# A change to a kernel

A Trainium2 kernel in raw Bass. Each change is traced through the code before it is run; then its result is given, and at the end why.

## The inputs

From the reference program:

~~~python
D_MODEL = 1024
BATCH = 1
SEQ = 256
DEPTH = 1
POOL_WIDTH = D_MODEL // 2
POOL_WINDOWS = (2, 4, 8, 16)
POOL_GROUPS = len(POOL_WINDOWS)
POOL_GROUP_DIM = POOL_WIDTH // POOL_GROUPS
HEAD_DIM = 64
ATTN_WIDTH = D_MODEL - POOL_WIDTH
ATTN_HEADS = ATTN_WIDTH // HEAD_DIM
MIX_WIDTH = POOL_WIDTH + ATTN_WIDTH
MOBA_BLOCK = 256
MOBA_TOPK = 3
Q_CHUNK = 128
ROPE_THETA = 10000.0
MEM_LEN = 256
XATTN_HEADS = 4
XATTN_HEAD_DIM = D_MODEL // XATTN_HEADS
D_FF = 2816
CONV_WIDTH = 3
EPS = 1e-6
GRID_W = 64
CTX_LEN = 256
N_HEADS = 6
QK_NOPE_DIM = 128
QK_ROPE_DIM = 64
V_HEAD_DIM = 128
Q_LORA_RANK = 384
KV_LORA_RANK = 256
MLA_WIDTH = N_HEADS * V_HEAD_DIM
FOURIER_GROUPS = 4
FOURIER_GROUP_DIM = 64
FOURIER_WIDTH = FOURIER_GROUPS * FOURIER_GROUP_DIM
MIX_WIDTH_2 = MLA_WIDTH + FOURIER_WIDTH
IN_PROJ_WIDTH = FOURIER_WIDTH + Q_LORA_RANK + KV_LORA_RANK + QK_ROPE_DIM
ROPE_BASE = 10000.0
Q_BLOCK = 128
N_EXPERTS = 32
TOP_K = 4
D_FF_2 = 1024
SWIGLU_LIMIT = 7.0
RMS_EPS = 1e-6
def setup_inputs(seed=0):
    out = dict(first_inputs(seed))
    for name, value in second_inputs(seed + 1).items():
        if name != "x":
            out[name + "_2"] = value
    return out
def setup_inputs(seed=0):
    import zlib
    import numpy as np
    out = dict(_drawn_inputs(seed))
    spreads = {}
    factors = {'q_norm_g': 2.785,
     'norm_xattn_g': 3.32,
     'xq_norm_g': 3.2,
     'conv_b': 4.195,
     'b_mod_2': 2.775,
     'norm_attn_pre_2': 3.139,
     'norm_attn_post_2': 3.244,
     'norm_ffn_post_2': 5.172,
     'norm_q_lat_2': 7.01,
     'norm_kv_lat_2': 5.187,
     'b_router_2': 3.148,
     'b_gate_2': 8.0,
     'b_up_2': 8.0,
     'b_down_2': 8.0}
    for name, (base, spread) in spreads.items():
        noise = np.random.default_rng([zlib.crc32(name.encode()), seed]).standard_normal(out[name].shape)
        drawn = base * np.exp(spread * noise) if base else spread * noise
        out[name] = __import__('jax').numpy.asarray(drawn.astype(out[name].dtype))
    for name, factor in factors.items():
        out[name] = (out[name] * factor).astype(out[name].dtype)
    return out
~~~

## The kernel

This version passes the check below. Parts that the changes do not touch are left out, as marked.

~~~python
import concourse.bass as bass
import numpy as np
from concourse import mybir
from contextlib import ExitStack
D, T, P = 1024, 256, 128
DC = D // P
RING = 12
TILES = 16
HEADS, HEAD = 8, 64
XHEADS, XHEAD = 4, 256
FF = 2816
FF_CHUNKS = FF // P
LHEADS, NOPE, ROPE, VDIM = 6, 128, 64, 128
QLAT, KVLAT, FOUR = 384, 256, 256
EXPERTS, TOPK = 32, 4
SLOTS = 64
PART = 4
ITEM_CHUNKS = 3 * PART
# ... lines 19 to 23 left out
EXPERT_CHUNKS = ITEM_CHUNKS * EXPERTS
# ... lines 25 to 27 left out
STASHED = range(2 * PART + (AHEAD - 1) * ITEM_CHUNKS, 2 * PART + (AHEAD - 1) * ITEM_CHUNKS + STASH)
DOUBLE = 20
FIXED = OPENING + 1
ORDER = list(range(EXPERTS - 1, -1, -1))
ORDER.insert(AHEAD, ORDER.pop(OPENING))
# ... lines 33 to 45 stand in the diff
    return at - (STASH if at < LATE.start else BESIDE)
def expert_at(place):
# ... lines 48 to 54 stand in the diff
    + ["s4", "s5", "s6", "s7", "vx10", "vx11", "o0", "o1", "t4", "t5", "t6", "t7"]
    + ["o2", "o3", "wo0", "wo1", "wo2", "wo3"]
    + ["xq0", "xn_sum", "xq1", "xq2", "xqs0", "xq3", "xqs1"]
    + ["ct0", "ct1", "co0", "co1", "ct2", "ct3", "co2", "co3"]
# ... lines 59 to 63 left out
    + [n for h in range(0, LHEADS, 2) for n in
       [f"at{h}0", f"at{h + 1}0", f"at{h}1", f"at{h + 1}1", f"ao{h}"] + ([f"ao{h + 1}"] if h + 2 < LHEADS else [])]
    + ["xt0", "xt1", "xt2", "xt3", f"ao{LHEADS - 1}"]
    + ["w2o0", "w2o1", "w2o2", "yt0", "yt1", "w2o3", "yt2", "yt3", "gt"]
# ... lines 68 to 74 stand in the diff
FF_FIRST = len(STREAM)
FF_STREAM = 3 * (FF_CHUNKS // 2)
STREAM += [None] * FF_STREAM
FF_AFTER = len(STREAM)
STREAM += (
    ["xkv", "xrq", "xql", "xfo"]
    + ["kn1", "kn5", "qn2", "qn2"] + ["w2o2", "w2o2", "w2o3", "w2o3"]
# ... lines 82 to 88 stand in the diff
MOD_ROUNDS, MOD_N = 3, 2 * D
def mod_steps(n):
# ... lines 91 to 97 stand in the diff
MODULATED = ["n"]
TABLE = {}
for _name, _n in (("causal", 384), ("blocks", 128), ("turn1", 128), ("cos1", 256), ("sin1", 256),
                  ("ident", 128), ("turn2", 128), ("inverse", 64), ("iota", 128),
# ... lines 102 to 106 left out
for _name, _n in (("mem_g", 8), ("mix_g", 8), ("xattn_g", 8), ("ffn_g", 8), ("apre", 8),
                  ("apost", 8), ("fpre", 8), ("fpost", 8), ("pool_scale", 4), ("q_g", 1),
                  ("k_g", 1), ("xq_g", 2), ("xk_g", 2), ("qlat_g", 3), ("kvlat_g", 2),
# ... lines 110 to 112 left out
PARAM_N = sum(n for _, n in PARAM.values())
def build_program(nc, x_in, mem_in, ctx_in, front_w, gate_w, up_w, down_w, table_in, param_in,
# ... lines 115 to 118 left out
    MUL, ADD, SUB = ALU.mult, ALU.add, ALU.subtract
    stack = ExitStack()
    with stack:
        def sb(name, shape, dtype=F32):
            return stack.enter_context(nc.sbuf_tensor(name, shape, dtype))
        def sem(name):
            return stack.enter_context(nc.semaphore(name))
        ring = sb("ring", [P, RING, TILES * P])
        X = sb("residual", [P, DC, T])
        H = sb("normed", [P, DC, T])
        CT = sb("context_slab", [P, DC, T])
        SQ = sb("squares", [P, DC, T])
        M = sb("memory_slab", [P, DC, T])
        KX = sb("cross_keys_slab", [P, DC, T])
        VX = sb("cross_values_slab", [P, DC, T])
        BIG = sb("big_slab", [P, 3 * DC, T])
        PR = sb("probs_slab", [P, 4, 512])
        PT = sb("probs_turned_slab", [P, DC, T])
        MIX = sb("mixed_slab", [P, DC, T])
        HOLD = sb("held_slab", [P, DC, T])
        tab = sb("tab", [P, TABLE_N])
        par = sb("par", [P, PARAM_N])
# ... lines 141 to 148 left out
        ones = sb("ones", [P, P])
# ... lines 150 to 162 left out
        def param(name, i=0, n=None):
            at, size = PARAM[name]
            return par[:, at + i:at + i + (n or 1)]
        ident = const("ident")
        QK, TMP, U, V = BIG[:, 0:8, :], BIG[:, 8:16, :], BIG[:, 16:20, :], BIG[:, 20:24, :]
# ... lines 168 to 174 left out
        KVL = M[:, 3:7, :].rearrange("p (c t) n -> p c (t n)", c=2)
# ... lines 176 to 229 left out
        stash = [flat(s, i, DC) for s, i in ((HOLD, 0), (M, 0), (VX, 0), (KX, 0), (BIG, 0), (PT, 0),
                                             (BIG, DC), (BIG, 2 * DC))]
        late_slab = stash[3:7]
        mod_w = [flat(s, 0, DC) for s in (HOLD, M, KX, PT)]
        mod_sum = [[flat(BIG, 2 * DC, DC), flat(MIX, 0, DC)], [flat(MIX2, 0, DC)], [flat(BIG, 2 * DC, DC)]]
# ... lines 235 to 256 left out
        s_in = {n: sem(f"loaded_{n}") for n in
                ("x0", "x1", "x2", "x3", "mem", "ctx", "tab", "par", "pool", "dft", "moe_tables", "moe_bias", "wr",
# ... lines 259 to 265 left out
        mod_here = [sem(f"modulation_here{i}") for i in range(4)]
        s_mod_sum = sem("first_modulation_summed")
        s_mod_turned = sem("first_modulation_turned")
        s_mod_taken = sem("first_modulation_taken")
# ... lines 270 to 275 stand in the diff
        s_h = sem("normed_ready")
        s_wide_h = sem("wide_normed_ready")
        s_rs = sem("times_rstd_ready")
        s_mod_h = sem("modulated_ready")
# ... lines 280 to 346 left out
        def slot_bank(name):
            return bank[NUMBER[name] % 4]
        def full(eng, name):
            eng.wait_ge(product_done, NUMBER[name] + 1)
        def read(eng, name):
            eng.wait_ge(evacuated[NUMBER[name] % 4], NUMBER[name] // 4 + 1)
        def evac(eng, ins, name):
            ins.then_inc(evacuated[NUMBER[name] % 4], 1)
            read(eng, name)
        def squared(eng, stage):
            eng.wait_ge(s_sq, SQUARES.index(stage) + 1)
        def squared_pair(eng, stage, j):
            eng.wait_ge(s_wide_sq, WIDE_SQUARES.index(stage) * 4 + j + 1)
        def summed(eng, stage):
            eng.wait_ge(s_sum, SUMMED.index(stage) + 1)
# ... lines 362 to 371 left out
        def over(ap, n):
            return ap.unsqueeze(1).broadcast_to([ap.shape[0], n, ap.shape[1]])
        def pair(ap):
            return ap.rearrange("p (c n) -> p c n", c=2)
        ff_conv = [[BIG[:, 4 * h + i, :] for i in range(4)] for h in range(2)]
        ff_act = [BIG[:, 8 + i, :] for i in range(4)]
# ... lines 378 to 387 stand in the diff
                if q < 2:
                    sp.wait_ge(s_ff_up, q + 1)
                elif q == FF_STREAM - 1 or (q - 2) % 3 == 2:
                    sp.wait_ge(s_ff_down, (q - 2) // 3 + 1)
                else:
                    sp.wait_ge(s_ff_up, 2 + 2 * ((q - 2) // 3) + (q - 2) % 3 + 1)
            for n in range(FRONT):
                if n >= RING:
                    before = n - RING
                    if STREAM[before] is None:
                        ff_released(before - FF_FIRST)
# ... lines 399 to 405 stand in the diff
            def load_pair(w, e, p, r):
                slot = slot_of(r)
                sp.dma_start(ring[:, slot:slot + 2, :], w[e, p].rearrange("p (c n) -> p c n", c=2))\
                    .then_inc(expert_here[slot], 16)
            def load_one(to, w, e, c, here):
                at = (c % 2) * TILES * P
                sp.dma_start(to, w[e, c // 2][:, at:at + TILES * P]).then_inc(here, 16)
# ... lines 413 to 418 left out
            def pair_at(at, w, e, p):
                r = ring_turn(at)
                if r < RING:
                    full(sp, front_in(slot_of(r)))
                    full(sp, front_in(slot_of(r + 1)))
                else:
                    sp.wait_ge(s_chunk, in_turn[r - RING] + 2)
# ... lines 426 to 431 left out
            for i, at in enumerate(STASHED):
                if i == 0:
                    sp.wait_ge(s_mod, mod_steps(MOD_ROUNDS * DC))
                elif i == 1:
                    full(sp, "qn2")
                elif i == 2:
                    sp.wait_ge(s_rot, 7)
                elif i == 3:
                    sp.wait_ge(s_scored, 2 * LHEADS)
                elif i == 5:
                    full(sp, f"ao{LHEADS - 1}")
                load_one(stash[i], (gate_w, up_w)[i // PART], expert_at(AHEAD), i % PART, stash_here[i])
            load_opening(range(RING - 4, len(opening)))
            sp.wait_ge(s_order, 1)
            def ordered(place):
                return sp.value_load(order_i[0:1, bass.ds(place, 1)], min_val=0, max_val=EXPERTS - 1)
            def load_place(place, now, before, held=None):
                for part, (w, e) in enumerate(((gate_w, now), (up_w, now), (down_w, before))):
                    for p in range(2):
                        at = 2 * PART + (place - 1) * ITEM_CHUNKS + part * PART + 2 * p
                        if at not in STASHED and at not in LATE:
                            pair_at(at, w, e, p)
                    if held is not None and part == 0:
                        sp.wait_ge(s_chunk, STASHED.stop)
                        for c in range(len(LATE)):
                            load_one(late_slab[c], gate_w, held, c, late_here[c])
            def load_places(first, end, beside):
                with sp.Fori(first, end) as at:
                    now, before = ordered(at), ordered(at - 1)
                    for part, (w, e) in enumerate(((gate_w, now), (up_w, now), (down_w, before))):
                        for p in range(2):
                            c = 2 * PART + part * PART + 2 * p
                            sp.wait_ge(s_chunk, (at - 1) * ITEM_CHUNKS + (c + 2 - RING))
                            load_pair(w, e, p, c - beside)
            load_places(OPENING, AHEAD, 0)
            for place in (AHEAD, AHEAD + 1):
                load_place(place, ordered(place), ordered(place - 1))
            load_places(AHEAD + 2, DOUBLE + 2, STASH)
            load_place(DOUBLE + 2, ordered(DOUBLE + 2), ordered(DOUBLE + 1), ordered(HELD))
# ... lines 471 to 476 stand in the diff
            load_pair(down_w, last, 0, r)
            for c in (2, 3):
                sp.wait_ge(s_chunk, EXPERT_CHUNKS - PART + c - RING + 1)
                load_one(ring[:, slot_of(r + c), :], down_w, last, c, expert_here[slot_of(r + c)])
            sp.wait_ge(s_router, 3)
            n = sp.value_load(n_extra[0:1, 0:1], min_val=0, max_val=EXTRA_MAX)
            with sp.If(n > 0):
                with sp.Fori(0, n) as i:
                    e = sp.value_load(extra_e[0:1, bass.ds(i, 1)], min_val=0, max_val=EXPERTS - 1)
                    for part, w in enumerate((gate_w, up_w, down_w)):
                        for p in range(2):
                            at = PART * part + 2 * p
                            sp.wait_ge(s_chunk, i * ITEM_CHUNKS + (EXPERT_CHUNKS + at + 2 - RING))
                            load_pair(w, e, p, EXPERT_CHUNKS + at - BESIDE)
            for j in range(4):
                t, half = divmod(j, 2)
                sp.wait_ge(s_final, j + 1)
                sp.dma_start(out[t, :, half * HALF:(half + 1) * HALF],
                             UTOK[:, t, half * HALF:(half + 1) * HALF]).then_inc(s_out, 16)
# ... lines 496 to 503 stand in the diff
                pool.dma_start(mod_w[n % 4], mod_w_in[n]).then_inc(mod_here[n % 4], 16)
            full(pool, "vx11")
            load_mod(0)
# ... lines 507 to 509 left out
            full(pool, "co3")
            load_mod(3)
            pool.dma_start(DFT[:, 0:5, :], dft_in[:, 0:5, :]).then_inc(s_in["dft"], 16)
            pool.dma_start(DFT[:, 6:8, :], dft_in[:, 5:7, :]).then_inc(s_in["dft"], 16)
            pool.dma_start(DFT[:, 5, :], fourier_w_in).then_inc(s_in["dft"], 16)
            pool.dma_start(router_w, router_w_in).then_inc(s_in["wr"], 16)
            pool.dma_start(router_b, router_b_in.partition_broadcast(P)).then_inc(s_in["wr"], 16)
# ... lines 517 to 526 left out
            full(pool, f"at{LHEADS - 1}1")
            pool.dma_start(mix_gain, rows[0].partition_broadcast(P)).then_inc(s_in["mix_gain"], 16)
            full(pool, "w2o3")
            pool.dma_start(b_down, b_down_in).then_inc(s_in["moe_tables"], 16)
            pool.wait_ge(s_lg, 2)
            pool.dma_start(b_gate, b_gate_in).then_inc(s_in["moe_bias"], 16)
            pool.dma_start(b_up, b_up_in).then_inc(s_in["moe_bias"], 16)
            pool.wait_ge(s_chunk, 2 * PART + 1)
            pool.dma_start(out_gain, rows[1].partition_broadcast(P)).then_inc(s_in["out_gain"], 16)
            pool.wait_ge(s_in["out_gain"], 16)
            pool.wait_ge(s_in["wr"], 32)
            pool.wait_ge(s_in["moe_tables"], 16)
            pool.wait_ge(s_in["moe_bias"], 32)
        @block.tensor
        def _(pe):
            turn = [0]
            def begin(name):
                assert PRODUCTS[turn[0]] == name, (PRODUCTS[turn[0]], name)
                if turn[0] >= 4:
                    read(pe, PRODUCTS[turn[0] - 4])
                turn[0] += 1
                return slot_bank(name)
# ... lines 549 to 557 left out
            def project(name, first, k_chunks, moving, m_chunks=2, width=T, ready=None):
                o = begin(name)
                for m in range(m_chunks):
                    for k in range(k_chunks):
                        if ready and m == 0:
                            ready(k)
                        mm = pe.matmul(o[:, m * width:(m + 1) * width], tile(first + m * k_chunks + k),
                                       moving(k), start=(k == 0), stop=(k == k_chunks - 1))
                end(mm)
            def keep_warm(n, idle=None):
                for _ in range(n):
                    pe.matmul((idle or bank[7])[:, 0:P], ones[:, :], ones[:, :], start=True, stop=True)
            def sum_squares(name, of, ready):
                o = begin(name)
                for k in range(DC):
                    ready(k)
                    mm = pe.matmul(o[:, 0:T], ones[:, :], of[:, k, :], start=(k == 0), stop=(k == DC - 1))
# ... lines 575 to 577 left out
            def sum_added(o, of, chunks, stage):
                summed(pe, stage)
                for k in range(chunks):
                    mm = pe.matmul(o[:, 0:T], ones[:, :], of[:, k, :], start=(k == 0), stop=(k == chunks - 1))
                end(mm)
# ... lines 583 to 591 left out
            def turn_modulation(r, to):
                if r == 0:
                    pe.wait_ge(s_mod_read, 1)
                else:
                    read(pe, f"mods{r}")
                for j in range(4):
                    mm = pe.transpose(to[:, j * P:(j + 1) * P], mod_n[r][:, j * P:(j + 1) * P], ident)
# ... lines 599 to 613 stand in the diff
                    mm = pe.matmul(o[:, :], H[:, k, t * P:(t + 1) * P],
                                   tile(FIRST_CHUNK["v"] * TILES + 4 * k, 4),
                                   start=(k == 0), stop=(k == DC - 1))
                end(mm)
            sum_added(begin("ctx_sum"), VX, 1, "ctx")
            pe.wait_ge(s_in["tab"], 16)
            for i, name in enumerate(("qs0", "qs1", "ks0", "ks1")):
                squared(pe, name[0] + name[2])
                o = begin(name)
                end(pe.matmul(o[:, :], const("blocks"), SQ[:, 2 * i:2 * i + 2, :], start=True, stop=True))
            pe.wait_ge(s_pooled, 1)
            pe.wait_ge(s_in["pool"], 16)
            for j in range(2):
                o = begin(f"pm{j}")
                for g in range(2):
                    mm = pe.matmul(o[:, g * T:(g + 1) * T], pool_w[:, 2 * j + g, :],
                                   MIX[:, 4 + 2 * j + g, :], start=True, stop=True)
                end(mm)
            def head_sums(name, j, stage):
                o = begin(name)
                summed(pe, stage)
                end(pe.matmul(o[:, :], ones[:, :], SQ[:, 4 * j:4 * j + 4:2, :], start=True, stop=True))
            normed_stage(pe, "mem")
            for j in range(4):
                project(f"kx{j}", (FIRST_CHUNK["kx"] + j) * TILES, DC, lambda k: M[:, k, :])
                if j == 1:
                    for i, name in enumerate(("qr0", "qr1", "kr0", "kr1")):
                        normed_stage(pe, name[0] + name[2])
                        o = begin(name)
                        end(pe.matmul(o[:, :], const("turn1"), QK[:, 2 * i:2 * i + 2, :],
                                      start=True, stop=True))
            head_sums("kxs0", 0, "kx0")
            head_sums("kxs1", 1, "kx1")
            def cross_values(half, t):
                first = FIRST_CHUNK["vx1" if half else "vx"] * TILES
                o = begin(f"vx{half}{t}")
# ... lines 650 to 661 left out
            def turn_probs(h):
                pe.wait_ge(s_soft, h + 1)
                o = begin(f"t{h}")
# ... lines 665 to 668 left out
            def attend(j):
                o = begin(f"o{j}")
# ... lines 671 to 695 left out
                turn_probs(h)
            attend(2)
            attend(3)
            for j in range(4):
# ... lines 700 to 713 stand in the diff
                        ready=(lambda k: normed_chunk(pe, "xn", k)) if j == 0 else None)
                if j == 0:
                    summed(pe, "xn")
                    o = begin("xn_sum")
                    for t in range(2):
                        for c in range(2):
                            mm = pe.matmul(o[:, t:t + 1], SQ[:, c, t * P:(t + 1) * P], ones[:, 0:1],
# ... lines 721 to 724 left out
            def cross_scores(h):
                normed_stage(pe, "kx1")
                read(pe, f"xq{h}")
                for t in range(2):
                    for c in range(2):
                        mm = pe.matmul(cross_bank[h][:, t * T:(t + 1) * T],
                                       QK[:, 2 * h + c, t * P:(t + 1) * P],
                                       KX[:, 2 * h + c, :], start=(c == 0), stop=(c == 1))
                mm.then_inc(s_cross_scored, 1)
            def turn_cross(h):
                pe.wait_ge(s_soft, HEADS + h + 1)
                o = begin(f"ct{h}")
# ... lines 737 to 741 left out
            def cross_attend(h):
                o = begin(f"co{h}")
# ... lines 744 to 763 left out
            for j in range(4):
                project(f"xo{j}", (FIRST_CHUNK["xo"] + j) * TILES, DC, lambda k: MIX[:, k, :],
                        ready=(lambda k: read(pe, f"co{k // 2}")) if j == 0 else None)
# ... lines 767 to 865 left out
            pe.wait_ge(s_in["dft"], 48)
# ... lines 867 to 1001 left out
            pe.wait_ge(s_in["wr"], 32)
# ... lines 1003 to 1043 left out
            pe.matmul(counts_at, ones[:, :], picked[:, 1, :], start=False, stop=True).then_inc(s_rk, 1)
            def sum_base():
# ... lines 1046 to 1052 left out
                pe.wait_ge(s_in["moe_tables"], 16)
# ... lines 1054 to 1120 left out
            def expert(e, m, turns, first, next_pair, here=None, combined=None, later=False):
                if m == 0:
                    pe.wait_ge(s_xs, here * 2)
                expert_product(bank_gate, member(m), range(4), first, turns)
                if combined is not None:
                    combine(combined)
                pe.wait_ge(s_up_n, e)
                expert_product(bank_up, member(m), range(2), first + PART, turns)
                pe.wait_ge(s_gate_n, e + 1)
                pe.wait_ge(s_up_b, e)
                turn_blocks(gate_n, s_gate_t)
                expert_product(bank_up, member(m), range(2, 4), first + PART, turns)
                pe.wait_ge(s_weighted, e)
                turn_weights()
                if next_pair is not None:
                    gather(next_pair, lambda: pe.wait_ge(s_gate_b, e + 1))
                    pe.wait_ge(s_xs, next_pair * 4 + 2)
                pe.wait_ge(s_ea, e)
                expert_product(bank_down, activated(1 - m), range(2), first + 2 * PART, turns)
                pe.wait_ge(s_up_n, e + 1)
                pe.wait_ge(s_gate_b, e + 1)
                if next_pair is not None:
                    pe.wait_ge(s_xs, next_pair * 4 + 4)
                turn_blocks(up_n, s_up_t)
                expert_product(bank_down, activated(1 - m), range(2, 4), first + 2 * PART, turns)
                if later:
                    pe.wait_ge(s_gtev, e)
                else:
                    combine(e)
# ... lines 1150 to 1182 left out
            def chunk_of(e):
                return 2 * PART + (e - 1) * ITEM_CHUNKS
# ... lines 1185 to 1226 left out
            for e in (1, 2):
                expert(e, e % 2, None, chunk_of(e), e // 2 + 1 if e % 2 else None, e + 2,
                       e - 1 if e > 1 else None, True)
            with pe.Fori(1, AHEAD // 2 - 1) as g:
                expert(g * 2 + 1, 1, g * 2, 2 * PART, g + 1, None, g * 2, True)
                expert(g * 2 + 2, 0, g * 2, 2 * PART + ITEM_CHUNKS, None, g * 2 + 4, g * 2 + 1, True)
            for e in (AHEAD - 1, AHEAD):
                expert(e, e % 2, None, chunk_of(e), e // 2 + 1 if e % 2 else None, e + 2, e - 1, True)
            with pe.Fori(AHEAD // 2, DOUBLE // 2 - 1) as g:
                expert(g * 2 + 1, 1, g * 2, 2 * PART - STASH, g + 1, None, g * 2, True)
                expert(g * 2 + 2, 0, g * 2, 2 * PART + ITEM_CHUNKS - STASH, None, g * 2 + 4, g * 2 + 1, True)
            expert(DOUBLE - 1, 1, None, chunk_of(DOUBLE - 1), DOUBLE // 2, None, DOUBLE - 2)
            double_expert(DOUBLE)
            expert_after_double(DOUBLE + 1)
            with pe.Fori(0, (HELD - DOUBLE) // 2 - 1) as g:
                expert(g * 2 + DOUBLE + 2, 1, g * 2 + DOUBLE + 1, 2 * PART - STASH,
                       g + DOUBLE // 2 + 2, None, None, True)
# ... lines 1244 to 1250 stand in the diff
            expert_product(bank_up, activated(0), range(1), EXPERT_CHUNKS - PART, None)
            combine(EXPERTS - 1)
            expert_product(bank_up, activated(0), range(1, 4), EXPERT_CHUNKS - PART, None)
            combine(EXPERTS, GT_last)
            pe.wait_ge(s_router, 3)
            n = pe.value_load(n_extra[0:1, 0:1], min_val=0, max_val=EXTRA_MAX)
            with pe.If(n > 0):
                with pe.Fori(0, n) as i:
# ... lines 1259 to 1263 left out
                    expert_product(bank_gate, member(0), range(4), EXPERT_CHUNKS - BESIDE, i)
                    expert_product(bank_up, member(0), range(2), EXPERT_CHUNKS - BESIDE + PART, i)
# ... lines 1266 to 1269 left out
                    expert_product(bank_up, member(0), range(2, 4), EXPERT_CHUNKS - BESIDE + PART, i)
# ... lines 1271 to 1273 left out
                    keep_warm(11, bank_up)
                    pe.wait_ge(s_ea, item + 1)
                    expert_product(bank_down, activated(0), range(4), EXPERT_CHUNKS - BESIDE + 2 * PART, i)
                    keep_warm(3, bank_up)
# ... lines 1278 to 1280 left out
        def _(act):
            n_act, n_sq = [0], [0]
            def step(ins):
                ins.then_inc(s_act, 1)
                n_act[0] += 1
                act.wait_ge(s_act, n_act[0])
# ... lines 1287 to 1294 left out
            def gained_squares(ready, to, gain, done):
                for j in range(4):
                    ready(j)
                    for c in (2 * j, 2 * j + 1):
                        act.activation(to[:, c, :], X[:, c, :], ACT.Copy, scale=param(gain, c)).then_inc(done, 1)
                    act.activation(SQ[:, 2 * j:2 * j + 2, :], X[:, 2 * j:2 * j + 2, :], ACT.Square)\
# ... lines 1301 to 1307 left out
            def root(name, out_, in_, scale):
                full(act, name)
                evac(act, act.activation(out_, in_, ACT.Sqrt, bias=eps[:, 0:1], scale=scale), name)
            def square_and_copy(name, sq, to, in_):
                full(act, name)
                squares(sq, in_)
                evac(act, act.activation(to, in_, ACT.Copy), name)
            def load_table(function):
                act.activation(stats[:, 80:81], eps[:, 0:1], function)
            def copy_out(name, to, in_):
                full(act, name)
                evac(act, act.activation(to, in_, ACT.Copy), name)
            act.wait_ge(s_dve, 2)
            load_table(ACT.Sqrt)
            wide_squares(lambda j: act.wait_ge(s_in[f"x{j}"], 16), to=H)
            root("x_sum", MIX[:, 0, :], slot_bank("x_sum")[:, 0:T], 1.0 / D)
            act.wait_ge(s_in["mem"], 16)
            squares(PT[:, :, :], M[:, :, :])
            act.wait_ge(s_in["par"], 16)
            act.activation(param("c", 0, 16), param("c", 0, 16), ACT.Silu).then_inc(s_silu_c, 1)
            for i, name in enumerate(("q0", "q1", "k0", "k1")):
                square_and_copy(name, SQ[:, 2 * i:2 * i + 2, :], QK[:, 2 * i:2 * i + 2, :],
                                pair(slot_bank(name)))
# ... lines 1331 to 1339 stand in the diff
            for i, name in enumerate(("qs0", "qs1", "ks0", "ks1")):
                root(name, SQ[:, 2 * i:2 * i + 2, :], pair(slot_bank(name)), 1.0 / HEAD)
            normed_stage(act, "k1")
            for j in range(4):
                square_and_copy(f"kx{j}", SQ[:, 2 * j:2 * j + 2, :], KX[:, 2 * j:2 * j + 2, :],
                                pair(slot_bank(f"kx{j}")))
            for j in range(2):
                root(f"kxs{j}", SQ[:, 4 * j:4 * j + 2, :], pair(slot_bank(f"kxs{j}")), 1.0 / XHEAD)
            def cross_values(half, t):
                copy_out(f"vx{half}{t}", VXt[:, t, half * 512:(half + 1) * 512],
                         slot_bank(f"vx{half}{t}")[:, :])
# ... lines 1351 to 1365 left out
            for h in range(4):
                copy_out(f"t{h}", PTu[:, h % 4, 0:3 * P], slot_bank(f"t{h}")[:, 0:3 * P])
# ... lines 1368 to 1371 left out
            for j in (0, 1):
                copy_out(f"o{j}", MIX[:, 4 + j, :], slot_bank(f"o{j}")[:, 0:T])
            for h in range(4, 8):
                copy_out(f"t{h}", PTu[:, h % 4, 0:3 * P], slot_bank(f"t{h}")[:, 0:3 * P])
            for j in (2, 3):
                copy_out(f"o{j}", MIX[:, 4 + j, :], slot_bank(f"o{j}")[:, 0:T])
# ... lines 1378 to 1575 left out
            def expert(e, next_pair):
                gate_and_up(e, e * ITEM_CHUNKS, e * ITEM_CHUNKS + PART)
                if next_pair is not None:
                    tokens(next_pair)
                down(e * ITEM_CHUNKS + 2 * PART)
            def double_expert(e):
                act.wait_ge(s_chunk, e * ITEM_CHUNKS)
                act.activation(wide_gate_n[:, 0:HALF], bank_gate[:, :], ACT.Copy)
                act.activation(wide_gate_n[:, HALF:D], bank_up[:, :], ACT.Copy).then_inc(s_gate_n, 1)
                act.wait_ge(s_chunk, e * ITEM_CHUNKS + PART)
# ... lines 1586 to 1591 left out
            def expert_after_double(e):
                gate_and_up(e, e * ITEM_CHUNKS, e * ITEM_CHUNKS + PART)
                act.wait_ge(s_chunk, e * ITEM_CHUNKS + 2 * PART)
# ... lines 1595 to 1627 left out
        def _(dve):
            n_dve, n_h, n_soft, n_rot = [0], [0], [0], [0]
            def step(ins, to=s_dve, n=n_dve):
                ins.then_inc(to, 1)
                n[0] += 1
                dve.wait_ge(to, n[0])
# ... lines 1634 to 1660 left out
            def add_heads(j):
                dve.tensor_tensor(SQ[:, 4 * j:4 * j + 4:2, :], SQ[:, 4 * j:4 * j + 4:2, :],
                                  SQ[:, 4 * j + 1:4 * j + 4:2, :], ADD).then_inc(s_sum, 1)
            def add_products(names, stage, between=None):
                for j, name in enumerate(names):
                    full(dve, name)
                    evac(dve, dve.tensor_tensor(X[:, 2 * j:2 * j + 2, :], pair(slot_bank(name)),
                                                X[:, 2 * j:2 * j + 2, :], ADD), name)
# ... lines 1669 to 1672 left out
            def taken(r, of):
                n = MOD_N // P
                return dve.tensor_tensor(mod[:, r * n:(r + 1) * n, :],
                                         of[:, :].rearrange("p (m v) -> p m v", v=32)[:, :, 0:2],
                                         bcast(param("b_mod", r * n, n), 2), ADD)
            def take_mod(r):
                full(dve, f"modt{r}")
                evac(dve, taken(r, slot_bank(f"modt{r}")), f"modt{r}")
            def modulate(r, k):
# ... lines 1682 to 1686 left out
                for v, to in enumerate(mod_sum[r]):
                    c = param("c", 2 * k + v)
# ... lines 1689 to 1694 left out
            def fold(gain_at, gain, i, v, plus_one, done=None):
                m = mod[:, i * DC:(i + 1) * DC, v]
                if plus_one:
                    step(dve.scalar_tensor_tensor(out=gains[:, gain_at, :], in0=m, scalar=1.0,
                                                  in1=param(gain, 0, DC), op0=ADD, op1=MUL))
                else:
                    ins = dve.tensor_tensor(gains[:, gain_at, :], m, param(gain, 0, DC), MUL)
                    step(ins, done or s_dve, n_gains if done else n_dve)
# ... lines 1703 to 1714 stand in the diff
            step(dve.reciprocal(MIX[:, 1, :], MIX[:, 1, :]))
            dve.wait_ge(s_in["mem"], 16)
            scale_all(M, M, lambda c: param("mem_g", c), MIX[:, 1, :], DC)
            dve.wait_ge(s_in["tab"], 16)
            squared(dve, "ctx")
            halve(VX, "ctx")
            read(dve, "u0")
            read(dve, "u1")
            A, B = TMP[:, 0:4, :], TMP[:, 4:8, :]
            for src, dst, g, w in ((U, A, 0, 1), (A, B, 1, 2), (B, A, 2, 4), (A, B, 3, 8)):
                step(dve.tensor_copy(dst[:, g:4, 0:w], src[:, g:4, 0:w]))
                step(dve.tensor_tensor(dst[:, g:4, w:T], src[:, g:4, w:T], src[:, g:4, 0:T - w], ADD))
            for g in range(4):
                s = (A, B)[g % 2]
                inv = const("inverse")[:, 16 * g:16 * g + 16]
                pooled = MIX[:, 4 + g, :]
                step(dve.tensor_tensor(pooled[:, 0:16], s[:, g, 0:16], inv, MUL))
                step(dve.tensor_tensor(pooled[:, 0:16], pooled[:, 0:16], U[:, g, 0:16], SUB))
                ins = dve.scalar_tensor_tensor(out=pooled[:, 16:T], in0=s[:, g, 16:T],
                                               scalar=1.0 / 2 ** (g + 1), in1=U[:, g, 16:T],
# ... lines 1735 to 1739 left out
            for i, name in enumerate(("qs0", "qs1", "ks0", "ks1")):
# ... lines 1741 to 1743 left out
                qk = QK[:, 2 * i:2 * i + 2, :]
                normed(dve.scalar_tensor_tensor(out=qk, in0=qk, scalar=param("q_g" if i < 2 else "k_g"),
                                                in1=rs, op0=MUL, op1=MUL))
            for j in range(2):
                full(dve, f"pm{j}")
                for g in range(2):
                    ins = dve.tensor_scalar(MIX[:, 2 * j + g, :],
                                            slot_bank(f"pm{j}")[:, g * T:(g + 1) * T],
                                            param("pool_scale", 2 * j + g), None, MUL)
# ... lines 1753 to 1791 left out
            def causal_max(h):
                full(dve, f"s{h}")
                p = PR[:, h % 4, :]
                evac(dve, dve.scalar_tensor_tensor(out=p[:, 0:3 * P], in0=slot_bank(f"s{h}")[:, 0:3 * P],
                                                   scalar=HEAD ** -0.5, in1=const("causal"),
                                                   op0=MUL, op1=ADD), f"s{h}")
                dve.tensor_reduce(stats[:, 2 * h:2 * h + 1], p[:, 0:P], AX.X, ALU.max, negate=True)
                step(dve.tensor_reduce(stats[:, 2 * h + 1:2 * h + 2], p[:, P:3 * P], AX.X, ALU.max,
# ... lines 1800 to 1810 left out
            cross_norm(("kxs0", "kxs1"), KX, "xk_g")
            add_products(["wo0", "wo1", "wo2", "wo3"], "xn")
            full(dve, "xn_sum")
            evac(dve, dve.tensor_scalar(x_mean[:, :], slot_bank("xn_sum")[:, 0:2], EPS / D, EPS * EPS,
                                        MUL, ADD), "xn_sum")
            def query_mean(j):
                name = f"xqs{j}"
                full(dve, name)
                evac(dve, dve.scalar_tensor_tensor(
                    out=pair(q_scale[:, 4 * j:4 * j + 4]), in0=pair(slot_bank(name)[:, 0:4]),
                    scalar=1.0 / XHEAD, in1=over(x_mean[:, :], 2), op0=MUL, op1=ADD), name)
# ... lines 1822 to 1829 stand in the diff
                for i in range(2):
                    step(dve.tensor_reduce(stats[:, at + i:at + i + 1], cross_bank[h][:, i * T:(i + 1) * T],
                                           AX.X, ALU.max, negate=True))
# ... lines 1833 to 1847 left out
            def norm_context(j):
                if j == 0:
                    read(dve, "ctx_sum")
# ... lines 1851 to 1865 left out
            dve.tensor_tensor(first_up, pair(bank[0][:, :]), over(SQ[:, 0, :], 2), MUL).then_inc(s_ff_first, 1)
# ... lines 1867 to 1918 left out
            for j in range(4):
                dve.tensor_tensor(X[:, 2 * j:2 * j + 2, :], pair(ff_total[j]),
                                  X[:, 2 * j:2 * j + 2, :], ADD).then_inc(s_res, 1)
# ... lines 1922 to 1941 left out
            for c in range(2):
                for t in range(2):
                    kv = KVL[:, c, t * T:(t + 1) * T]
# ... lines 1945 to 1950 left out
            dve.wait_ge(s_in["dft"], 48)
# ... lines 1952 to 1978 left out
            dve.wait_ge(s_in["wr"], 32)
# ... lines 1980 to 2037 left out
            dve.wait_ge(s_in["mix_gain"], 16)
# ... lines 2039 to 2041 left out
            dve.tensor_scalar(shift_wide, ones[:, :], shift_e, None, MUL).then_inc(s_shift_w, 1)
# ... lines 2043 to 2091 left out
            def expert(item, e, m):
                gate_side(item, e)
                weights_turned(item - 1)
                weigh(e, ranks_of(e))
                up_side(item, e, m)
# ... lines 2097 to 2173 left out
            dve.wait_ge(s_in["moe_bias"], 32)
# ... lines 2175 to 2186 left out
            dve.wait_ge(s_gath, DOUBLE)
            pick_wide(fullest)
            expert(DOUBLE - 1, ordered(DOUBLE - 1), 1)
            dve.wait_ge(s_gath, DOUBLE + 2)
# ... lines 2191 to 2193 left out
            with dve.Fori(0, (EXPERTS - DOUBLE) // 2 - 1) as g:
                dve.wait_ge(s_gath, g * 2 + DOUBLE + 4)
# ... lines 2196 to 2215 left out
            dve.wait_ge(s_in["out_gain"], 16)
# ... lines 2217 to 2245 left out
def constants():
# ... lines 2247 to 2281 left out
    put("swap", expert_at(DOUBLE) - natural)
# ... lines 2283 to 2300 left out
def stationary(w):
    k, m = w.shape
    return w.reshape(k // P, P, m // P, P).transpose(2, 0, 1, 3).reshape(-1, P, P)
def moving(w):
    k, m = w.shape
    return w.reshape(k // P, P, m // P, P).transpose(0, 2, 1, 3).reshape(-1, P, P)
def lay_out(i):
    f = np.float32
    a = {k: np.asarray(v) for k, v in i.items()}
    w_in, w_up, w_down = a["w_in"][0], a["w_up"][0], a["w_down"][0]
# ... lines 2311 to 2318 stand in the diff
    down = moving(w_down).reshape(FF_CHUNKS, DC, P, P)
    both = lambda n: up[:, n].reshape(-1, P, P)
    for s in range(FF_CHUNKS // 2):
        tiles += [both(2 * s), both(2 * s + 1)]
        if s:
            tiles += [down[2 * s - 2], down[2 * s - 1]]
    tiles += [down[FF_CHUNKS - 2], down[FF_CHUNKS - 1]]
    f0 = FOUR
    q0, kv0, r0 = f0, f0 + QLAT, f0 + QLAT + KVLAT
    rope = w_in2[:, r0:r0 + ROPE]
    tiles += [stationary(w_in2[:, kv0:kv0 + KVLAT]),
              stationary(np.concatenate([rope, rope], 1)), stationary(w_in2[:, q0:q0 + QLAT]),
              stationary(w_in2[:, 0:FOUR]),
              moving(kv_up[:, :, NOPE:].reshape(KVLAT, -1)),
              stationary(kv_up[:, :, :NOPE].reshape(KVLAT, -1)),
              stationary(q_up[:, :, NOPE:].reshape(QLAT, -1)),
              stationary(q_up[:, :, :NOPE].reshape(QLAT, -1)),
              np.zeros((13, P, P), f), moving(a["w_out_2"][0][:, 0:HALF]), moving(a["w_out_2"][0][:, HALF:])]
    front = np.concatenate(tiles).reshape(FRONT, TILES, P, P).transpose(0, 2, 1, 3)
# ... lines 2338 to 2342 left out
    par = np.zeros((P, PARAM_N), f)
    def put(name, v):
        at, n = PARAM[name]
        par[:, at:at + n] = v
    for name, source in (("mem_g", "norm_mem_g"), ("mix_g", "norm_mix_g"),
# ... lines 2348 to 2350 left out
                         ("pool_scale", "pool_scale"), ("xq_g", "xq_norm_g"),
                         ("xk_g", "xk_norm_g"), ("qlat_g", "norm_q_lat_2"),
# ... lines 2353 to 2395 left out
~~~

## The check

Each version is built for the chip and then run in the instruction-level simulator with its race detector on. The run must end, and the outputs must be finite and agree with the reference within bounds. A version can fail by a data race, a semaphore race, a deadlock, NaN or inf, wrong values, a read of memory that it has not written, or a refusal by the build. The simulator fills memory that was never written with NaN and refuses most reads of bytes that still belong to an earlier tile.

## Change 1, to the kernel above

~~~diff
--- before.py
+++ after.py
@@ -33,13 +33,13 @@
 PAIRS = DOUBLE // 2 + 1 + (EXPERTS - DOUBLE) // 2
 PLACES = EXPERTS + 2
 FIRST_SLOT = 2
-HELD = EXPERTS - 2
+HELD = DOUBLE + 4
 LATE = range(2 * PART + (HELD - 1) * ITEM_CHUNKS, 2 * PART + (HELD - 1) * ITEM_CHUNKS + 4)
 BESIDE = STASH + len(LATE)
 LAST_CHUNK = EXPERT_CHUNKS - 1 - BESIDE
 assert STASH % 2 == 0 and STASHED.start % 2 == 0 and len(LATE) % 2 == 0
 assert RING == ITEM_CHUNKS and DOUBLE % 2 == 0 and AHEAD % 2 == 0 and OPENING < AHEAD < DOUBLE - 2
-assert HELD % 2 == 0 and DOUBLE + 2 < HELD
+assert HELD % 2 == 0 and DOUBLE + 2 < HELD < EXPERTS - 4
 def ring_turn(at):
     if at < STASHED.start:
         return at
@@ -48,7 +48,7 @@
     return ORDER[place]
 NEG = -1.0e30
 PRODUCTS = (
-    ["x_sum", "q0", "q1", "k0", "k1", "mem_sum", "u0", "u1", "v0", "v1", "ctx_sum"]
+    ["x_sum", "u0", "u1", "q0", "q1", "k0", "k1", "mem_sum", "v0", "v1", "ctx_sum"]
     + ["qs0", "qs1", "ks0", "ks1", "pm0", "pm1"]
     + ["kx0", "kx1", "qr0", "qr1", "kr0", "kr1", "kx2", "kx3", "kxs0", "kxs1"]
     + ["s0", "s1", "s2", "s3", "vx00", "vx01", "t0", "t1", "t2", "t3"]
@@ -68,7 +68,7 @@
 )
 NUMBER = {name: n for n, name in enumerate(PRODUCTS)}
 STREAM = (
-    ["q0", "q1", "k0", "k1", "u0", "u1", "v1", "v1"]
+    ["u0", "u1", "q0", "q1", "k0", "k1", "v1", "v1"]
     + ["kx0", "kx1", "kx2", "kx3", "vx01", "vx01", "vx11", "vx11"]
     + ["wo0", "wo1", "wo2", "wo3"] + ["xq0", "xq1", "xq2", "xq3"] + ["xo0", "xo1", "xo2", "xo3"]
 )
@@ -82,7 +82,7 @@
 )
 FRONT = len(STREAM)
 FRONT_SLOT = (FIRST_SLOT - FRONT) % RING
-FIRST_CHUNK = {"q": 0, "k": 2, "u": 4, "v": 6, "kx": 8, "vx": 12, "vx1": 14, "wo": 16,
+FIRST_CHUNK = {"u": 0, "q": 2, "k": 4, "v": 6, "kx": 8, "vx": 12, "vx1": 14, "wo": 16,
                "xq": 20, "xo": 24, "ff": FF_FIRST,
                "in2": FF_AFTER, "up2": FF_AFTER + 4, "w2o": FF_AFTER + 8}
 assert FF_FIRST == FIRST_CHUNK["xo"] + 4
@@ -91,7 +91,7 @@
     return 2 * n if n <= DC else n + DC
 SQUARES = ["mem", "q0", "q1", "k0", "k1", "ctx", "kx0", "kx1", "kx2", "kx3",
            "xq0", "xq1", "xq2", "xq3", "kv", "ql"]
-SUMMED = ["mem", "ctx", "kx0", "kx1", "xn", "f", "n", "kv"]
+SUMMED = ["mem", "ctx", "kx0", "kx1", "xn", "xq0", "xq1", "f", "n", "kv"]
 WIDE_SQUARES = ["x", "xn", "f", "n"]
 NORMED = ["mem", "q0", "q1", "k0", "k1", "kx0", "kx1", "ctx", "kv", "ql"]
 WIDE_NORMED = ["x", "xn", "f"]
@@ -270,6 +270,7 @@
         s_row_of = sem("condition_rows_ready")
         s_q_root = sem("cross_query_roots")
         s_ff_gained = sem("first_up_input_ready")
+        s_x_gained = sem("first_input_ready")
         s_f_sum = sem("ff_input_summed")
         s_f_root = sem("ff_input_root")
         s_ff_first = sem("first_up_scaled")
@@ -378,10 +379,10 @@
         block = stack.enter_context(nc.Block())
         @block.sync
         def _(sp):
+            sp.dma_start(par[:, :], param_in).then_inc(s_in["par"], 16)
             for j in range(4):
                 sp.dma_start(X[:, 2 * j:2 * j + 2, :], x_in[:, 2 * j:2 * j + 2, :])\
                     .then_inc(s_in[f"x{j}"], 16)
-            sp.dma_start(par[:, :], param_in).then_inc(s_in["par"], 16)
             def load(n):
                 sp.dma_start(ring[:, (n + FRONT_SLOT) % RING, :], front_w[n]).then_inc(chunk_here[n % RING], 16)
             def ff_released(q):
@@ -399,7 +400,7 @@
                     else:
                         full(sp, STREAM[before])
                 load(n)
-                if n == 1:
+                if n == 3:
                     sp.dma_start(M[:, :, :], mem_in).then_inc(s_in["mem"], 16)
             def slot_of(r):
                 return (r + FIRST_SLOT) % RING
@@ -471,6 +472,7 @@
             load_places(DOUBLE + 3, HELD, STASH)
             for place in (HELD, HELD + 1):
                 load_place(place, ordered(place), ordered(place - 1))
+            load_places(HELD + 2, EXPERTS, BESIDE)
             last = ordered(EXPERTS - 1)
             r = EXPERT_CHUNKS - PART - BESIDE
             sp.wait_ge(s_chunk, EXPERT_CHUNKS - PART + 2 - RING)
@@ -496,8 +498,9 @@
             sp.wait_ge(s_out, 64)
         @block.gpsimd
         def _(pool):
+            pool.wait_ge(s_in["x3"], 16)
             pool.dma_start(tab[:, :], table_in).then_inc(s_in["tab"], 16)
-            pool.wait_ge(s_in["x3"], 16)
+            full(pool, "u0")
             pool.dma_start(CT[:, :, :], ctx_in).then_inc(s_in["ctx"], 16)
             pool.dma_start(pool_w, pool_w_in).then_inc(s_in["pool"], 16)
             def load_mod(n):
@@ -599,15 +602,16 @@
                 return mm
             h_of = lambda k: H[:, k, :]
             pe.wait_ge(s_dve, 1)
-            keep_warm(20)
+            keep_warm(14)
             sum_wide("x_sum", "x", H)
-            keep_warm(14)
-            for w in "qku":
+            for j in range(2):
+                project(f"u{j}", (FIRST_CHUNK["u"] + j) * TILES, DC, lambda k: KX[:, k, :],
+                        ready=(lambda k: pe.wait_ge(s_x_gained, k + 1)) if j == 0 else None)
+            for w in "qk":
                 for j in range(2):
                     project(f"{w}{j}", (FIRST_CHUNK[w] + j) * TILES, DC, h_of,
                             ready=(lambda k: normed_chunk(pe, "x", k)) if (w, j) == ("q", 0) else None)
-                if w == "k":
-                    sum_added(begin("mem_sum"), PT, 1, "mem")
+            sum_added(begin("mem_sum"), PT, 1, "mem")
             for t in range(2):
                 o = begin(f"v{t}")
                 for k in range(DC):
@@ -700,14 +704,12 @@
                 project(f"wo{j}", (FIRST_CHUNK["wo"] + j) * TILES, DC, lambda k: MIX[:, k, :],
                         ready=(lambda k: read(pe, f"o{min(k, 3)}")) if j == 0 else None)
             def query_sums(j):
-                squared(pe, f"xq{2 * j + 1}")
+                summed(pe, f"xq{j}")
                 o = begin(f"xqs{j}")
                 for i in range(2):
                     for t in range(2):
-                        for c in range(2):
-                            mm = pe.matmul(o[:, 2 * i + t:2 * i + t + 1],
-                                           SQ[:, 4 * j + 2 * i + c, t * P:(t + 1) * P], ones[:, 0:1],
-                                           start=(c == 0), stop=(c == 1))
+                        mm = pe.matmul(o[:, 2 * i + t:2 * i + t + 1], SQ[:, 4 * j + 2 * i, t * P:(t + 1) * P],
+                                       ones[:, 0:1], start=True, stop=True)
                 end(mm)
             for j in range(4):
                 project(f"xq{j}", (FIRST_CHUNK["xq"] + j) * TILES, DC, h_of,
@@ -1244,7 +1246,13 @@
                 expert(g * 2 + DOUBLE + 3, 0, g * 2 + DOUBLE + 1, 2 * PART + ITEM_CHUNKS - STASH, None,
                        g * 2 + DOUBLE + 6, g * 2 + DOUBLE + 2)
             expert(HELD, 1, None, chunk_of(HELD), HELD // 2 + 1, None, None, True)
-            expert(HELD + 1, 0, None, chunk_of(HELD + 1), None, HELD + 4, HELD, True)
+            expert(HELD + 1, 0, None, chunk_of(HELD + 1), None, HELD + 4, HELD)
+            with pe.Fori(HELD // 2 + 1, EXPERTS // 2 - 1) as g:
+                expert(g * 2, 1, g * 2 - 1, 2 * PART - BESIDE, g + 1, None, None, True)
+                expert(g * 2 + 1, 0, g * 2 - 1, 2 * PART + ITEM_CHUNKS - BESIDE, None, g * 2 + 4, g * 2)
+            last = EXPERTS - 1
+            expert(last - 1, 1, None, chunk_of(last - 1), last // 2 + 1, None, None, True)
+            expert(last, 0, None, chunk_of(last), None, last + 3, last - 1, True)
             pe.wait_ge(s_weighted, EXPERTS)
             turn_weights()
             pe.wait_ge(s_ea, EXPERTS)
@@ -1331,9 +1339,6 @@
             root("mem_sum", MIX[:, 1, :], slot_bank("mem_sum")[:, 0:T], 1.0 / D)
             act.wait_ge(s_in["ctx"], 16)
             squares(VX[:, :, :], CT[:, :, :])
-            for name in ("u0", "u1"):
-                j = int(name[1])
-                copy_out(name, U[:, 2 * j:2 * j + 2, :], pair(slot_bank(name)))
             for t in range(2):
                 copy_out(f"v{t}", V1[:, t, :], slot_bank(f"v{t}")[:, :])
             root("ctx_sum", ctx_rstd[:, :], slot_bank("ctx_sum")[:, 0:T], 1.0 / D)
@@ -1703,12 +1708,19 @@
             step(dve.memset(ones[:, :], 1.0))
             step(dve.memset(eps[:, :], EPS))
             dve.wait_ge(s_in["par"], 16)
-            step(dve.tensor_tensor(param("xk_g", 0, 2), param("xk_g", 0, 2), param("xq_g", 0, 2), MUL))
             for j in range(4):
                 dve.wait_ge(s_in[f"x{j}"], 16)
+                for c in (2 * j, 2 * j + 1):
+                    dve.tensor_scalar(KX[:, c, :], X[:, c, :], param("mix_g", c), None, MUL)\
+                        .then_inc(s_x_gained, 1)
+            step(dve.tensor_tensor(param("xk_g", 0, 2), param("xk_g", 0, 2), param("xq_g", 0, 2), MUL))
             read(dve, "x_sum")
             step(dve.reciprocal(MIX[:, 0, :], MIX[:, 0, :]))
             norm_residual("mix_g", MIX[:, 0, :])
+            for j in range(2):
+                full(dve, f"u{j}")
+                evac(dve, dve.tensor_tensor(U[:, 2 * j:2 * j + 2, :], pair(slot_bank(f"u{j}")),
+                                            over(MIX[:, 0, :], 2), MUL), f"u{j}")
             squared(dve, "mem")
             halve(PT, "mem")
             read(dve, "mem_sum")
@@ -1822,8 +1834,12 @@
             def query_scale(j):
                 dve.wait_ge(s_q_root, j + 1)
                 step(dve.reciprocal(q_scale[:, 4 * j:4 * j + 4], q_scale[:, 4 * j:4 * j + 4]))
+            squared(dve, "xq1")
+            add_heads(0)
             query_mean(0)
             query_scale(0)
+            squared(dve, "xq3")
+            add_heads(1)
             def cross_max(h):
                 at = 2 * ((HEADS + h) % 8)
                 dve.wait_ge(s_cross_scored, h + 1)
@@ -2311,8 +2327,8 @@
     w_xkv, w_in2 = a["w_xkv"][0], a["w_in_2"][0]
     q_up = a["w_q_up_2"][0].reshape(QLAT, LHEADS, NOPE + ROPE)
     kv_up = a["w_kv_up_2"][0].reshape(KVLAT, LHEADS, NOPE + VDIM)
-    tiles = [stationary(w_in[:, 512:1024]), stationary(w_in[:, 1024:1536]),
-             stationary(w_in[:, 0:512]), moving(w_in[:, 1536:2048]),
+    tiles = [stationary(w_in[:, 0:512]), stationary(w_in[:, 512:1024]),
+             stationary(w_in[:, 1024:1536]), moving(w_in[:, 1536:2048]),
              stationary(w_xkv[:, 0:D]), moving(w_xkv[:, D:D + 512]), moving(w_xkv[:, D + 512:])]
     tiles += [stationary(a["w_out"][0]), stationary(a["w_xq"][0]), stationary(a["w_xo"][0])]
     up = stationary(w_up).reshape(2, FF_CHUNKS, DC, P, P)
~~~

### Trace

1. The hunks, in order.
- `HELD` goes from 30 to 24, which moves `LATE`; one assert changes.
- `PRODUCTS`, `STREAM`, `FIRST_CHUNK`: u0 and u1 come before q and k, so bank numbers and ring chunks 0 to 5 change.
- `SUMMED` gains xq0 and xq1; semaphore `s_x_gained` is new.
- SP: `par` loads first, `M` loads after chunk 3, and `load_places(HELD + 2, EXPERTS, BESIDE)` is added.
- Pool: `tab` waits for x3, `ctx` for u0.
- PE: `keep_warm` is trimmed, u is projected from KX, mem_sum stays after k1, xqs uses summed squares, and a loop over experts 26 to 29 plus static 30 and 31 are added.
- ACT: the u copies go.
- DVE: KX = X * mix_g, the u evacuation scales by MIX[:, 0], and `add_heads` runs twice for xq.
- `lay_out`: weight tiles are reordered.

2. Weights. `stationary(w_in[:, 0:512])` gives 4 x 8 = 32 tiles, which is chunks 0 and 1. Then q fills 2-3, k fills 4-5, v fills 6-7. `FIRST_CHUNK` says u 0, q 2, k 4, v 6. `STREAM` names the last reader of each chunk in that order, so load 12 waits `full(sp, "u0")`, load 14 q0, load 16 k0. The layout and the release agree.

3. Product numbers: x_sum 0, u0 1, u1 2, q0 3, q1 4, k0 5, k1 6, mem_sum 7, v0 8, v1 9, ctx_sum 10. PE issues sum_wide, u0, u1, q0, q1, k0, k1, mem_sum, v0, v1, ctx_sum, so the assert in `begin` holds. Banks: u0 in 1, u1 in 2, k0 in 1, k1 in 2, mem_sum in 3, ctx_sum in 2. Bank 1's semaphore is now incremented by DVE (u0), then ACT (k0). Can the two increments be confused? k0's `begin` does `read(pe, "u0")`, and ACT evacuates k0 only after `full`, so the DVE increment is always earlier. Closed.

4. Can the start deadlock? DVE waits par and x0..x3, both issued first on SP, and writes KX in eight instructions, each incrementing `s_x_gained`. PE finishes x_sum (ACT squares, no DVE beyond step 2) and u0 waits `s_x_gained` 1..8. ACT roots x_sum; DVE reads it, takes the reciprocal, normalises, then does `full(dve, "u0")`. q0 needs the normalised chunks, which come before that wait. k0 needs u0 evacuated, which needs only u0 and MIX[:, 0]. mem_sum needs `halve(PT, "mem")`, after both u evacuations; PE by then has issued k1. No cycle.

5. KX contents and lifetime. The first printed writer is the new `tensor_scalar`; PE reads chunk k after count k+1. Next, ACT's `square_and_copy("kx0", ...)` writes KX[:, 0:2] after `full(act, "kx0")`. The skill page on TensorE states that matmuls complete in program order, so u0 and u1 have read KX by then. `load_mod(2)` into KX is in lines left out, but sits between the vx11 and co3 waits or later, so far after u1.

6. Value of u. X is [channel, token], and MIX[:, 0, :] holds 1/rms per token, equal on all partitions because x_sum used a ones matrix. (W^T (g*X)) * rstd equals W^T H. The operand `over(MIX[:, 0, :], 2)` has shape [P, 2, T], matching `pair(bank)`. One input is PSUM and the output is SBUF, legal on VectorE. The reciprocal into MIX[:, 0] is a `step`, so its own wait covers the same-engine read hazard of which the Trainium skill's VectorE page warns. `evac` waits on itself after writing U, and the later `read(dve, "u0")`/`read(dve, "u1")` still refer to these. U was also ACT's; ACT no longer writes it, and no printed ACT line reads it.

7. Moved waits. The `xk_g` step is later but still before `cross_norm`, and the first two `s_dve` counts (1 for PE, 2 for ACT) remain the two memsets. Pool: u0 does not depend on tab, ctx or pool_w, so `full(pool, "u0")` cannot lock. ACT's removed copies carried only the u evacuations, now DVE's. ACT's squares keep the order mem, q0..k1, ctx, so `SQUARES` counts hold.

8. Query sums. `add_heads(j)` adds chunks 4j+1 and 4j+3 into 4j and 4j+2; head 2j+i owns chunks 4j+2i and 4j+2i+1, so reading SQ[:, 4j+2i] with `start=True, stop=True` is the whole sum. Before it, `squared(dve, "xq1")` covers xq0 and xq1. PE waits `summed` index 5+1 = 6 and 7. DVE increments in order: mem, ctx, kx0, kx1, xn (needed before xn_sum's evacuation, which precedes), xq0, xq1, then f. The list agrees.

9. Could `squared(dve, "xq3")` lock? It stands after `query_scale(0)`, which waits for ACT's first root. xq3's bank predecessor is xn_sum, xqs1's is xq1; both are evacuated without DVE passing this point. A lock would need ACT to wait for a cross softmax before squaring xq3. The ACT order there is left out, but PE's list puts xq3 and xqs1 before ct0. A small residue stays open.

10. Late slabs. LATE = 8 + 23*12 = 284..287. Loads are still issued at place 22 after `s_chunk` reaches `STASHED.stop`, into the same slabs as before. Expert 24 now consumes them instead of 30. Place 24 skips its gate pairs, since 284 and 286 are in LATE. Chunk 288 has ring turn 276; turn 264 belongs to chunk 272. Place 25's gate 296 has turn 284, slot (284+2) % 12 = 10, and reuses turn 272, which is chunk 280.

11. New SP loop, place 26: first chunk 308, wait 25*12 + 8 + 2 - 12 = 298, meaning chunks 296 and 297 are used. Turn 296 reuses turn 284, which is chunk 296. Slot `slot_of(8 - 12)` = 10 also agrees. The last place, 31, loads gate and up of 31 and down of 30; the tail then loads down of 31 at r = 368, slot 10. Nothing is loaded twice or missed.

12. New PE loop, g = 13 and 14: e = 26, 27, 28, 29. For e = 26, turns 25 and first -4 give turn 25*12 - 4 = 296, as on SP; floor gives -4//12 = -1, so round 24 = 296//12. For e = 27, first 8, turns 25 give 308 = 8 + 26*12 - 12. `expert_product` is left out, so its use of a negative first is not seen. The next pair g+1 = e//2 + 1; `here` = g*2 + 4 = e + 3, matching HELD + 4 for HELD + 1 and last + 3 = 34.

13. Combines. The DOUBLE loop has (24-20)//2 - 1 = 1 trip, e = 22, 23. Expert 24 leaves its combine to 25, which does combine(24) and, no longer `later`, combine(25). 26/27 and 28/29 do the same. 30 leaves it, 31 does combine(30), and the tail does combine(31). Each appears once, in order, the same sequence as with HELD = 30. ACT and DVE printed loops do not use HELD.

14. Weighing. No fault follows from the printed lines. The riskiest new access is KX as the early moving operand, closed by `pe.wait_ge(s_x_gained, k + 1)` before it and `full(act, "kx0")` after it. The residue is the unseen ACT order near xq3 and the unseen handling of first = -4. The forecast is a pass.

Verdict before the run: it passes the check (chance of passing: 86 in 100).

### Result

The version passed the check. It also gave the right result on a Trainium2 chip.

## Why change 1 passed

A near version deadlocked:

~~~text
DeadlockException: Deadlock detected!
simulate(): machine quiescent with 10 timeline(s) still parked — deadlock:
  Core 0: DVE waits for PE, PE waits for DVE.
  The program has branches, so an instruction said to be still to come may never run.
  Core 0: DVE is stuck at I-7644 (FusedRegOps, just before kernel.py:2081): gate_turned (Sem208) is 26 and must be >= 27. PE I-4523 (Matmult, kernel.py:1107) would add 1, but comes 84 instructions after I-4403, where PE is stuck.
[cut]
~~~

From that version to this one:

~~~diff
--- before.py
+++ after.py
@@ -40,5 +40,5 @@
 assert STASH % 2 == 0 and STASHED.start % 2 == 0 and len(LATE) % 2 == 0
 assert RING == ITEM_CHUNKS and DOUBLE % 2 == 0 and AHEAD % 2 == 0 and OPENING < AHEAD < DOUBLE - 2
-assert HELD % 2 == 0 and DOUBLE + 2 < HELD
+assert HELD % 2 == 0 and DOUBLE + 2 < HELD < EXPERTS - 4
 def ring_turn(at):
     if at < STASHED.start:
@@ -473,4 +473,5 @@
             for place in (HELD, HELD + 1):
                 load_place(place, ordered(place), ordered(place - 1))
+            load_places(HELD + 2, EXPERTS, BESIDE)
             last = ordered(EXPERTS - 1)
             r = EXPERT_CHUNKS - PART - BESIDE
@@ -1246,5 +1247,11 @@
                        g * 2 + DOUBLE + 6, g * 2 + DOUBLE + 2)
             expert(HELD, 1, None, chunk_of(HELD), HELD // 2 + 1, None, None, True)
-            expert(HELD + 1, 0, None, chunk_of(HELD + 1), None, HELD + 4, HELD, True)
+            expert(HELD + 1, 0, None, chunk_of(HELD + 1), None, HELD + 4, HELD)
+            with pe.Fori(HELD // 2 + 1, EXPERTS // 2 - 1) as g:
+                expert(g * 2, 1, g * 2 - 1, 2 * PART - BESIDE, g + 1, None, None, True)
+                expert(g * 2 + 1, 0, g * 2 - 1, 2 * PART + ITEM_CHUNKS - BESIDE, None, g * 2 + 4, g * 2)
+            last = EXPERTS - 1
+            expert(last - 1, 1, None, chunk_of(last - 1), last // 2 + 1, None, None, True)
+            expert(last, 0, None, chunk_of(last), None, last + 3, last - 1, True)
             pe.wait_ge(s_weighted, EXPERTS)
             turn_weights()
~~~

The easiest break is `HELD` moving to 24. The printed DVE loop still follows `EXPERTS` (`(EXPERTS - DOUBLE) // 2 - 1`), while PE's loop after the double expert ends at `HELD`. With `HELD` = 24 PE runs experts 22 and 23 in one trip, then 24 and 25. Experts 26 to 31 exist only through `with pe.Fori(HELD // 2 + 1, EXPERTS // 2 - 1) as g:` (26 to 29) and the two calls for `last - 1` and `last`. On SP, `load_places(HELD + 2, EXPERTS, BESIDE)` brings places 26 to 31.

The near version lacks both. Its message has `gate_turned` at 26 where DVE needs 27, which fits the gates of experts 0 to 25 turned and DVE waiting for that of expert 26. PE is stuck at I-4403, likely `pe.wait_ge(s_weighted, EXPERTS)`, which follows expert 25 there. The matmul that would add 1 comes 84 instructions later, so neither side can move.

The rule comes from the code and the message: both engines must run the same number of experts. The new addressing agrees with SP: for expert 26 PE's turn is 25*12 - 4 = 296, and SP waits for 298 chunks, freeing 296 and 297, before loading slot 10.

The trace in hindsight. The forecast was right. Steps 11 to 13 decided it: they recount the added SP and PE loops for experts 26 to 31 and find each load and each combine once, which is what the near version lacked. Step 14 ranked the early KX operand as the riskiest instead; the near version's run points to the expert loops.

Three places rested on left-out lines: `load_mod(2)` in step 5, ACT's order near xq3 in step 9, and `expert_product` with a first of -4 in step 12. The pass settles the last two doubts for the simulator, and the chip gave the right result too.

To carry over. When a constant that splits a run of expert steps is moved, count the trips on each engine and on the loader up to the final total, and check that the steps beyond the new split still have their loop on every one.
